# A change to a kernel

A Trainium2 kernel in raw Bass. Each change is traced through the code before it is run; then its result is given, and at the end why.

## The inputs

From the reference program:

~~~python
D_MODEL = 1024
BATCH = 1
SEQ = 1024
DEPTH = 1
DEC_BATCH = 1
DEC_SEQ = 1024
PAST_LEN = 128
MIX_WIDTH = D_MODEL
ATTN_WIDTH = MIX_WIDTH // 2
POOL_WIDTH = MIX_WIDTH - ATTN_WIDTH
HEAD_DIM = 64
N_HEADS = ATTN_WIDTH // HEAD_DIM
N_KV_HEADS = 2
GQA_GROUP = N_HEADS // N_KV_HEADS
KV_WIDTH = N_KV_HEADS * HEAD_DIM
ROT_PAIRS = HEAD_DIM // 4
ROPE_THETA = 10000.0
GRID_W = 64
Q_BLOCK = 128
POOL_WINDOWS = (2, 4, 8, 16)
N_POOL_GROUPS = len(POOL_WINDOWS)
POOL_GROUP_W = POOL_WIDTH // N_POOL_GROUPS
IN_WIDTH = ATTN_WIDTH + 2 * KV_WIDTH + POOL_WIDTH
N_EXPERTS = 16
CAPACITY_FACTOR = 2
D_FF = 2048
LN_EPS = 1e-5
RMS_EPS = 1e-6
ALPHA = (2.0 * DEPTH) ** 0.25
BETA = (8.0 * DEPTH) ** -0.25
kernel_name = "hybrid_attn_pool_ec_moe_encoder"
_drawn_inputs = setup_inputs
def setup_inputs(seed: int = 0) -> dict:
    key = jax.random.key(seed)
    ks = jax.random.split(key, 20)
    f32 = jnp.float32
    nrm = lambda k, shape, s: jax.random.normal(k, shape, f32) * s
    return {
        "x_prompt": jax.random.normal(ks[0], (BATCH, SEQ, D_MODEL), f32),
        "x_sample": jax.random.normal(ks[1], (DEC_BATCH, DEC_SEQ, D_MODEL), f32),
        "ln_in_g": 1.0 + nrm(ks[2], (D_MODEL,), 0.02),
        "ln_in_b": nrm(ks[3], (D_MODEL,), 0.02),
        "w_in": nrm(ks[4], (DEPTH, D_MODEL, IN_WIDTH), D_MODEL ** -0.5),
        "q_norm_g": 1.0 + nrm(ks[5], (DEPTH, HEAD_DIM), 0.02),
        "k_norm_g": 1.0 + nrm(ks[6], (DEPTH, HEAD_DIM), 0.02),
        "w_pool": nrm(ks[7], (DEPTH, N_POOL_GROUPS, POOL_GROUP_W, POOL_GROUP_W), POOL_GROUP_W ** -0.5),
        "pool_scale": 1.0 + nrm(ks[8], (DEPTH, POOL_WIDTH), 0.02),
        "w_out": nrm(ks[9], (DEPTH, MIX_WIDTH, D_MODEL), BETA * MIX_WIDTH ** -0.5),
        "ln1_g": 1.0 + nrm(ks[10], (DEPTH, D_MODEL), 0.02),
        "ln1_b": nrm(ks[11], (DEPTH, D_MODEL), 0.02),
        "w_router": nrm(ks[12], (DEPTH, D_MODEL, N_EXPERTS), D_MODEL ** -0.5),
        "w_gate": nrm(ks[13], (DEPTH, N_EXPERTS, D_MODEL, D_FF), D_MODEL ** -0.5),
        "w_up": nrm(ks[14], (DEPTH, N_EXPERTS, D_MODEL, D_FF), D_MODEL ** -0.5),
        "w_down": nrm(ks[15], (DEPTH, N_EXPERTS, D_FF, D_MODEL), BETA * D_FF ** -0.5),
        "ln2_g": 1.0 + nrm(ks[16], (DEPTH, D_MODEL), 0.02),
        "ln2_b": nrm(ks[17], (DEPTH, D_MODEL), 0.02),
    }
def setup_inputs(seed=0):
    import zlib
    import numpy as np
    out = dict(_drawn_inputs(seed))
    spreads = {}
    factors = {'ln_in_b': 2.867,
     'q_norm_g': 8.0,
     'k_norm_g': 8.0,
     'pool_scale': 7.677,
     'ln1_g': 2.688,
     'ln1_b': 2.755,
     'ln2_g': 2.855,
     'ln2_b': 2.874}
    for name, (base, spread) in spreads.items():
        noise = np.random.default_rng([zlib.crc32(name.encode()), seed]).standard_normal(out[name].shape)
        drawn = base * np.exp(spread * noise) if base else spread * noise
        out[name] = __import__('jax').numpy.asarray(drawn.astype(out[name].dtype))
    for name, factor in factors.items():
        out[name] = (out[name] * factor).astype(out[name].dtype)
    return out
~~~

## The kernel

This version passes the check below. Parts that the changes do not touch are left out, as marked.

~~~python
import numpy as np
from contextlib import ExitStack
import concourse.bass as bass
from concourse import mybir
def encoder_layer(nc, x, ln_in_g, ln_in_b, w_in, qk_gain, w_pool, pool_scale, w_out, ln1_g, ln1_b, w_router,
                  w_gate, w_up, w_down, ln2_g, ln2_b, rope_cos, rope_sin, pool_edge, eye, out):
    f32, f32r, u32 = mybir.dt.float32, mybir.dt.float32r, mybir.dt.uint32
    ALU, ACT, AX = mybir.AluOpType, mybir.ActivationFunctionType, mybir.AxisListType
    P = 128
    TOK, D = x.shape
    GROUPS = 2
    SEQ = TOK // GROUPS
    KD = D // P
    HD = 64
    HEADS, KVH = 8, 2
# ... lines 16 to 20 left out
    PAD = max(WINDOWS) // 2
    NW = len(WINDOWS)
    E, _, F = w_gate.shape
    KF = F // P
    CAP = 2 * SEQ // E
    LN_EPS, RMS_EPS, ALPHA = 1e-5, 1e-6, 2.0 ** 0.25
    TILES = TOK // P
    GT = SEQ // P
    def dram(name, shape, dt=f32):
        return nc.dram_tensor(name, shape, dt, kind="Internal").ap()
# ... lines 31 to 37 stand in the diff
    ctx = ExitStack()
    with ctx:
        def sem(name):
            return ctx.enter_context(nc.semaphore(name))
        def alloc(stack):
# ... lines 43 to 52 stand in the diff
            body(0, True, False)
            with eng.Fori(1, n - 1) as i:
                body(i, False, False)
            body(n - 1, False, True)
        sb = alloc(ctx)
# ... lines 58 to 67 left out
        sb, pb = alloc(sa), palloc(sa)
        PAIRS = TILES // 2
# ... lines 70 to 83 left out
        qkv = sb("qkv", [P, 2, KVH, KVC])
# ... lines 85 to 93 left out
        sb = alloc(keep)
        SLOTS = KVH * GROUPS
        QH = HEADS // KVH
        QC = QH * HD
        PAIR_H = QH // 2
        mix_at = sb("mix_at", [P, KVH, PAIR_H, TOK])
        mix_pl = sb("mix_pl", [P, NW, TOK])
        sB = ExitStack()
        sb, pb = alloc(sB), palloc(sB)
# ... lines 103 to 113 stand in the diff
        prob = sb("prob", [P, 2, SEQ])
        pt_h = sb("pt_h", [P, 2, GT, QB], f32r)
        pt_l = sb("pt_l", [P, 2, GT, QB], f32r)
        o_hl = sb("o_hl", [P, 2, QB])
        at_tok = sb("at_tok", [P, GT, 2 * HD])
        nmax = sb("nmax", [P, 2])
        rsum = sb("rsum", [P, 2 * GT])
        rinv = sb("rinv", [P, 2 * GT])
        ident_r = sb("ident_r", [P, P], f32r)
# ... lines 123 to 129 left out
        ps_s = [pb(f"ps_s{i}", [P, SEQ]) for i in range(2)]
        ps_t = [pb(f"ps_t{i}", [P, 4, P]) for i in range(2)]
        ps_pv = pb("ps_pv", [P, 512])
        ps_m = pb("ps_m", [P, 4, P])
        sB.close()
        sc = ExitStack()
        sb, pb = alloc(sc), palloc(sc)
# ... lines 137 to 163 left out
        sb, pb = alloc(se), palloc(se)
# ... lines 165 to 180 left out
        GOFF = 32
# ... lines 182 to 205 left out
        scat = [sem(f"scat{g}") for g in range(GROUPS)]
        sf = ExitStack()
        sb = alloc(sf)
        FR = 4
# ... lines 210 to 222 left out
        def used(e, c):
            if c < NUP:
                return gu_done, KF * e + 2 * (c // 2) + 2
# ... lines 226 to 233 stand in the diff
        m_full, m_free = sem("m_full"), sem("m_free")
        u_in, m_ready, pm_done, pl_ready = sem("u_in"), sem("m_ready"), sem("pm_done"), sem("pl_ready")
        pool_self = sem("pool_self")
# ... lines 237 to 263 stand in the diff
        win_hi, win_lo = sem("win_hi"), sem("win_lo")
        var_ready, sd_ready, xln_ready = sem("var_ready"), sem("sd_ready"), sem("xln_ready")
        xln_st = [sem(f"xln_st{i}") for i in range(2)]
        xt_done, xt_hi, xt_lo = sem("xt_done"), sem("xt_hi"), sem("xt_lo")
        q_done, kv_done, u_done = sem("q_done"), sem("kv_done"), sem("u_done")
        ss_ready, rms_sd = sem("ss_ready"), sem("rms_sd")
# ... lines 270 to 276 stand in the diff
        block = ctx.enter_context(nc.Block())
        @block.sync
        def _(sp):
            sp.dma_start(xin[:, 0, :], x[0:P, :]).then_inc(x_in[0], 16)
            sp.dma_start(xin[:, 1, :], x[P:2 * P, :]).then_inc(x_in[1], 16)
            for dst, src in ((ident[:, :], eye), (gain_b[:, 0, :], ln_in_g), (gain_b[:, 1, :], ln_in_b),
# ... lines 283 to 285 left out
                sp.dma_start(dst, src).then_inc(const_in, 16)
            for k in range(KD):
                if k >= RAW:
# ... lines 289 to 295 stand in the diff
                    rows = [bass.ds(at(sp, j * (2 * P) + k * P), P) for k in range(4)] if not (last_b and hf == 1) else \
                        [bass.ds(j * (2 * P) + k * P, P) for k in range(2)]
                    for tt in range(2):
                        sp.wait_ge(xln_ready, 2 * j + tt + 1)
                        sp.dma_start(xln_d[rows[tt], :], xln[:, tt, :]).then_inc(xln_st[tt], 16)
                        if not (last_b and hf == 1):
                            sp.dma_start(xin[:, tt, :], x[rows[2 + tt], :]).then_inc(x_in[tt], 16)
                    for tt in range(2):
                        sp.wait_ge(v_ready, 2 * j + tt + 1)
# ... lines 305 to 317 stand in the diff
                             (edge_t[:, :, :, :], pool_edge.rearrange("p (w s n) -> p w s n", w=NW, s=2)),
# ... lines 319 to 333 stand in the diff
                sp.dma_start(dst, src).then_inc(c_const, 16)
            for k in range(KM):
# ... lines 336 to 340 left out
            def stage_c(b, first, last_b):
                rows = [bass.ds(at(sp, (2 * b + k) * P), P) for k in range(2 if last_b else 4)]
                for sl in range(2):
                    i = 2 * b + sl
                    if not last_b:
                        sp.wait_ge(r_ready, 2 * i + 2)
                        sp.dma_start(res[:, sl, :], xln_d[rows[2 + sl], :]).then_inc(res_in[sl], 16)
                    sp.wait_ge(h_ready, i + 1)
                    sp.dma_start(h_d[rows[sl], :], hid[:, sl, :]).then_inc(h_st[sl], 16)
                    sp.wait_ge(acc_ready, i + 1)
                    sp.dma_start(acc_d[rows[sl], :], acc[:, sl, :]).then_inc(acc_st[sl], 16)
# ... lines 352 to 388 left out
        def _(pe):
            def stage_a(b, first, last_b):
                for hf in range(2):
# ... lines 392 to 404 left out
                    for tt in range(2):
# ... lines 406 to 408 left out
                        for ps, c0, c1, done in ((ps_q, 0, AW, q_done), (ps_kv, AW, QKVW, kv_done)):
# ... lines 410 to 412 left out
                            for k in range(KD):
# ... lines 414 to 417 left out
                                for n, (a, w) in enumerate(((xt_h, win_h), (xt_h, win_l), (xt_l, win_h))):
                                    last = nc.tensor.matmul(ps[:, 0:c1 - c0], a[:, hf, k, t], w[:, k, c0:c1],
                                                            start=k == 0 and n == 0, stop=k == KD - 1 and n == 2)
                            last.then_inc(done, 1)
                    for cp in range(2):
                        if not start:
                            pe.wait_ge(u_ready, 2 * j - 1 + cp)
                        for c in range(2):
                            c0 = QKVW + (2 * cp + c) * P
                            for k in range(KD):
                                for n, (w, a) in enumerate(((win_h, xt_h), (win_h, xt_l), (win_l, xt_h))):
                                    last = nc.tensor.matmul(ps_u[cp][:, c, :], w[:, k, c0:c0 + P], a[:, hf, k, :],
                                                            start=k == 0 and n == 0, stop=k == KD - 1 and n == 2)
                        last.then_inc(u_done, 1)
            steps(pe, PAIRS // 2, stage_a)
# ... lines 433 to 468 stand in the diff
                        if not (first and t == 0):
                            pe.wait_ge(pt_lo, 2 * (NSTEP * s + t) + r - 1)
                        for c in range(4):
                            k = 4 * r + c
                            last = nc.tensor.transpose(ps_t[r][:, c, :], prob[:, t % 2, k * P:(k + 1) * P], ident[:, :])
                        last.then_inc(t_done, 1)
# ... lines 475 to 481 stand in the diff
                        for n, pt in enumerate((pt_h, pt_l)):
                            last = nc.tensor.matmul(ps_pv[:, 0:QB], v_hl[:, k, :], pt[:, b % 2, k, :],
                                                    start=k == 0 and n == 0, stop=k == GT - 1 and n == 1)
                    last.then_inc(pv_done, 1)
                def add_halves(b):
                    pe.wait_ge(o_ready, NQB * s + b + 1)
                    m_turn(("add", b))
                    for c in range(2):
                        last = nc.tensor.matmul(ps_m[:, c, 0:HD], o_hl[:, b % 2, c * P:(c + 1) * P], ident2[:, :],
                                                start=True, stop=True)
                    last.then_inc(m_full, 1)
                def back(b):
                    m_turn(("back", b))
                    for c in range(2):
# ... lines 496 to 520 stand in the diff
                if n >= 2:
                    pe.wait_ge(pl_ready, n - 1)
                for c in range(SEQ // 512):
                    last = nc.tensor.matmul(ps_s[n % 2][:, c * 512:(c + 1) * 512], wp_sb[:, w, :],
                                            mix_pl[:, w, g * SEQ + c * 512:g * SEQ + (c + 1) * 512], start=True, stop=True)
                last.then_inc(pm_done, 1)
            stage_end(pe, 2)
            pe.wait_ge(c_const, 48)
            def out_proj(i, sl, c, start, first_tile):
# ... lines 530 to 533 left out
                for k in range(KM):
                    if first_tile and c == 0:
                        pe.wait_ge(wo_lo, k + 1)
                    cols = slice(c * 512, (c + 1) * 512)
                    for n, (a, w) in enumerate(((mx_h, wo_h), (mx_h, wo_l), (mx_l, wo_h))):
                        last = nc.tensor.matmul(ps_o[sl][:, cols], a[:, sl, k, :], w[:, k, cols],
                                                start=k == 0 and n == 0, stop=k == KM - 1 and n == 2)
                last.then_inc(o_done, 1)
# ... lines 542 to 635 left out
        def _(act):
            act.wait_ge(eps_set, 1)
            def ln_in_sd(j):
                for tt in range(2):
                    act.wait_ge(var_ready, 2 * j + tt + 1)
                    nc.scalar.activation(sd[:, tt, :], mv[:, tt, 1:2], ACT.Sqrt, bias=eps[:, 0:1]).then_inc(sd_ready, 1)
            def stage_a(b, first, last_b):
                for hf in range(2):
                    j = 2 * b + hf
                    start = first and hf == 0
                    for tt in range(2):
# ... lines 647 to 650 left out
                        nc.scalar.activation(xt_h[:, hf, :, tt * P:(tt + 1) * P], ps_xt[tt][:, :, :], ACT.Copy).then_inc(xt_hi, 1)
                    for tt in range(2):
# ... lines 653 to 655 left out
                            act.wait_ge(ss_ready, i)
                        nc.scalar.activation(sq[:, 0:AW], ps_q[:, :], ACT.Square)
# ... lines 658 to 664 stand in the diff
                        nc.scalar.activation(rn[:, tt, 0:HEADS + KVH], ss[:, tt, 0:HEADS + KVH], ACT.Sqrt,
                                             bias=eps[:, 1:2], scale=1.0 / HD).then_inc(rms_sd, 1)
                    if not (last_b and hf == 1):
                        ln_in_sd(j + 1)
                    row = at(act, j * (2 * P))
                    for cp in range(2):
# ... lines 671 to 673 left out
                        nc.scalar.activation(ust[:, hf, 2 * cp:2 * cp + 2, :], ps_u[cp][:, :, :], ACT.Copy).then_inc(u_ready, 1)
                    act.wait_ge(u_ready, 2 * j + 2)
                    act.dma_start(ut_d[:, :, bass.ds(row, 2 * P)].rearrange("w p t -> p w t"),
                                  ust[:, hf, :, :]).then_inc(u_st[hf], 16)
            ln_in_sd(0)
            for k in range(KD):
                act.wait_ge(win_in[k % RAW], 16 * (k // RAW + 1))
                nc.scalar.activation(win_h[:, k, :], win_raw[:, k % RAW, :], ACT.Copy).then_inc(win_hi, 1)
# ... lines 682 to 712 stand in the diff
                        act.wait_ge(t_done, 2 * (NSTEP * s + t) + r + 1)
                        if t % 2 == 0 and r == 0 and not (first and b < 2):
# ... lines 715 to 750 stand in the diff
                act.wait_ge(b_const, 80)
                nc.scalar.activation(mix_pl[:, w, g * SEQ:(g + 1) * SEQ], ps_s[n % 2][:, :], ACT.Identity,
                                     scale=psc[:, w:w + 1]).then_inc(pl_ready, 1)
            stage_end(act, 2)
            def mix_hi(i, sl, start):
                if not start:
                    act.wait_ge(o_done, 2 * i - 2)
                cols = bass.ds(at(act, i * P), P)
                nc.scalar.activation(mx_h[:, sl, 0:NW, :], mix_at.rearrange("p v j t -> p (v j) t")[:, :, cols], ACT.Copy)
                nc.scalar.activation(mx_h[:, sl, NW:KM, :], mix_pl[:, :, cols], ACT.Copy).then_inc(mx_hi, 1)
            mix_hi(0, 0, True)
            for k in range(KM):
                act.wait_ge(wo_in[k % 2], 16 * (k // 2 + 1))
                nc.scalar.activation(wo_h[:, k, :], wo_raw[:, k % 2, :], ACT.Copy).then_inc(wo_hi, 1)
            def logit_copy(i):
                act.wait_ge(l_done, i + 1)
                nc.scalar.activation(logits[:, bass.ds(i, 1), :], ps_l[:, 0:E].unsqueeze(1), ACT.Copy).then_inc(l_ready, 1)
            def ht_copy(i, start):
# ... lines 769 to 771 left out
                nc.scalar.activation(ht[:, :, :], ps_ht[:, :, :], ACT.Copy).then_inc(ht_ready, 1)
# ... lines 773 to 835 left out
        def _(dve):
# ... lines 837 to 863 left out
            def stage_a(b, first, last_b):
                for hf in range(2):
                    j = 2 * b + hf
                    start = first and hf == 0
                    for tt in range(2):
                        i = 2 * j + tt
                        dve.wait_ge(xt_hi, i + 1)
                        nc.vector.tensor_tensor(xt_l[:, hf, :, tt * P:(tt + 1) * P], ps_xt[tt][:, :, :],
                                                xt_h[:, hf, :, tt * P:(tt + 1) * P].bitcast(f32), ALU.subtract).then_inc(xt_lo, 1)
                    for tt in range(2):
# ... lines 874 to 876 left out
                        nc.vector.reduce_sum(ss[:, tt, 0:H], sq[:, :].rearrange("p (h c) -> p h c", c=HD), axis=AX.X).then_inc(ss_ready, 1)
# ... lines 878 to 885 left out
                        nc.vector.tensor_tensor(qn[:, tt, AW:QKW].rearrange("p (h c) -> p h c", c=HD),
                                                ps_kv[:, 0:KVW].rearrange("p (h c) -> p h c", c=HD),
                                                rn[:, tt, HEADS:H].unsqueeze(2).to_broadcast([P, KVH, HD]),
# ... lines 889 to 893 left out
            ln_in_apply(0, True)
            for k in range(KD):
# ... lines 896 to 913 stand in the diff
                        dve.wait_ge(pt_hi, 2 * (NSTEP * s + t) + r + 1)
# ... lines 915 to 938 stand in the diff
                dve.wait_ge(mx_hi, i + 1)
                nc.vector.tensor_tensor(mx_l[:, sl, 0:NW, :], mix_at.rearrange("p v j t -> p (v j) t")[:, :, cols],
                                        mx_h[:, sl, 0:NW, :].bitcast(f32), ALU.subtract)
                nc.vector.tensor_tensor(mx_l[:, sl, NW:KM, :], mix_pl[:, :, cols],
                                        mx_h[:, sl, NW:KM, :].bitcast(f32), ALU.subtract).then_inc(mx_lo, 1)
            mix_lo(0, 0)
            for k in range(KM):
                dve.wait_ge(wo_hi, k + 1)
                nc.vector.tensor_tensor(wo_l[:, k, :], wo_raw[:, k % 2, :], wo_h[:, k, :].bitcast(f32),
                                        ALU.subtract).then_inc(wo_lo, 1)
# ... lines 949 to 1065 left out
        def _(pool):
            pool.wait_ge(const_in, 96)
            def stage_a(b, first, last_b):
                for hf in range(2):
                    j = 2 * b + hf
                    start = first and hf == 0
                    for tt in range(2):
# ... lines 1073 to 1080 left out
                        for s in range(2):
                            sn = sin_t[:, bass.ds(i, 1), :].rearrange("p t (a s c) -> p t a s c", s=2, c=16)[:, :, :, s, :]
# ... lines 1083 to 1085 left out
                        cs = cos_t[:, bass.ds(i, 1), :]
                        nc.gpsimd.tensor_tensor(qn3, qn3, cs.to_broadcast([P, H, HD]), ALU.mult)
# ... lines 1088 to 1094 stand in the diff
                                                           rot[:, c0:c1].rearrange("p (v c) -> p v c", v=KVH), ALU.add)
                        last.then_inc(roped, 1)
            steps(pool, PAIRS // 2, stage_a)
            stage_end(pool, 1)
            nc.gpsimd.memset(upad[:, 0:PAD], 0.0)
            nc.gpsimd.memset(upad[:, PAD + SEQ:], 0.0)
            def split_q(n):
                s, h = divmod(n, QH)
# ... lines 1103 to 1109 stand in the diff
                nc.gpsimd.tensor_tensor(q_hl[:, n % 2, :, HD:P], q, q_hl[:, n % 2, :, 0:HD].bitcast(f32),
                                        ALU.subtract).then_inc(q_split, 1)
            def pool_window(n):
                g, w = divmod(n, NW)
                if n:
                    pool.wait_ge(m_ready, n)
                pool.dma_start(upad[:, PAD:PAD + SEQ], ut_d[w, :, g * SEQ:(g + 1) * SEQ]).then_inc(u_in, 16)
                pool.wait_ge(u_in, 16 * n + 16)
                src, n_in, width = upad, SEQ + 2 * PAD, 1
                for k in range(w + 1):
# ... lines 1120 to 1123 left out
                    src, width = dst, 2 * width
# ... lines 1125 to 1191 left out
    rows = lambda v: np.ascontiguousarray(np.broadcast_to(v, (128, v.shape[-1])))
# ... lines 1193 to 1195 left out
    col = np.tile(np.arange(grid_w), seq // grid_w).astype(np.float32)[:, None] * inv.astype(np.float32)
# ... lines 1197 to 1229 left out
~~~

## The check

Each version is built for the chip and then run in the instruction-level simulator with its race detector on. The run must end, and the outputs must be finite and agree with the reference within bounds. A version can fail by a data race, a semaphore race, a deadlock, NaN or inf, wrong values, a read of memory that it has not written, or a refusal by the build. The simulator fills memory that was never written with NaN and refuses most reads of bytes that still belong to an earlier tile.

## Change 1, to the kernel above

~~~diff
--- before.py
+++ after.py
@@ -31,7 +31,8 @@
     xln_d = dram("xln_d", (TOK, D))
     KVC = AW // KVH + 2 * HD
     q_d = dram("q_d", (KVH * TOK, AW // KVH))
-    kv_d = dram("kv_d", (KVH * TOK, 2 * HD))
+    k_d = dram("k_d", (KVH * TOK, HD))
+    v_d = dram("v_d", (KVH * TOK, HD))
     ut_d = dram("ut_d", (NW, P, TOK))
     h_d = dram("h_d", (TOK, D))
     acc_d = dram("acc_d", (TOK, D))
@@ -43,10 +44,6 @@
             return lambda name, shape, dt=f32: stack.enter_context(nc.sbuf_tensor(name, shape, dt))
         def palloc(stack):
             return lambda name, shape, dt=f32: stack.enter_context(nc.psum_tensor(name, shape, dt))
-        def some_steps(eng, n, body):
-            body(0, True)
-            with eng.Fori(1, n) as i:
-                body(i, False)
         def at(eng, value):
             return value if isinstance(value, int) else eng.snap(value)
         def steps(eng, n, body):
@@ -103,11 +100,12 @@
         QB = 2 * P
         NQB = QH * SEQ // QB
         q_raw = sb("q_raw", [P, GT, QC])
-        kv_raw = sb("kv_raw", [P, GT, 2 * HD])
+        k_raw = sb("k_raw", [P, GT, HD])
+        v_raw = sb("v_raw", [P, GT, HD])
         kd_h = sb("kd_h", [P, GT, P], f32r)
         kd_l = sb("kd_l", [P, GT, P], f32r)
-        kt_h = sb("kt_h", [P, SEQ], f32r)
-        kt_l = sb("kt_l", [P, SEQ], f32r)
+        kt_h = sb("kt_h", [P, 2 * SEQ], f32r)
+        kt_l = sb("kt_l", [P, 2 * SEQ], f32r)
         v_hl = sb("v_hl", [P, GT, P], f32r)
         q_hl = sb("q_hl", [P, 2, GT, P], f32r)
         qt_hl = sb("qt_hl", [P, 2, SEQ], f32r)
@@ -226,8 +224,8 @@
             return dn_done, (KF // 2) * e + (c - NUP) + 1
         stage_over = sem("stage_over")
         ident_ready = sem("ident_ready")
-        b_const, q_in, kv_in = sem("b_const"), sem("q_in"), sem("kv_in")
-        k_hi, kv_split = sem("k_hi"), sem("kv_split")
+        b_const, q_in, k_in, v_in = sem("b_const"), sem("q_in"), sem("k_in"), sem("v_in")
+        k_hi, k_split, v_hi, v_split = sem("k_hi"), sem("k_split"), sem("v_hi"), sem("v_split")
         q_split = sem("q_split")
         s_done, max_ready, exp_ready, t_done = sem("s_done"), sem("max_ready"), sem("exp_ready"), sem("t_done")
         pt_hi, pt_lo, pv_done, o_ready = sem("pt_hi"), sem("pt_lo"), sem("pv_done"), sem("o_ready")
@@ -237,27 +235,41 @@
         def stage_end(eng, n):
             eng.drain().then_inc(stage_over, 1)
             eng.wait_ge(stage_over, 5 * n)
-        turns = [("K", 0, r) for r in range(GT // 4)] + [("K", 1, r) for r in range(GT // 4)]
-        turns += [("Q", 0, r) for r in range(GT // 4)]
         NSTEP = QH * GT
+        k_turn_at = {6: (0, 0), 8: (0, 1), 22: (1, 0), 24: (1, 1)}
         q_turn_at = {3: 0, 5: 1}
-        def after_step(t):
-            pv = t // 2 - 1 if t % 2 == 0 and 2 <= t <= NSTEP else None
-            add = (t - 3) // 2 if t % 2 == 1 and 3 <= t <= NSTEP + 1 else None
-            back = (t - 4) // 2 if t % 2 == 0 and 4 <= t <= NSTEP + 2 else None
+        def before_step(t, last):
+            found = []
+            if t in k_turn_at and not last:
+                found.append(("K", *k_turn_at[t]))
+            if t < NSTEP and t % GT in q_turn_at and not (last and t // GT + 1 == QH):
+                found.append(("Q", (t // GT + 1) % QH, q_turn_at[t % GT]))
+            return found
+        def after_step(t, start):
+            pv = t // 2 - 1 if t % 2 == 0 else None
+            add = (t - 3) // 2 if t % 2 == 1 else None
+            back = (t - 4) // 2 if t % 2 == 0 and t >= 2 else None
             if back is not None and (back // (NQB // QH)) % 2 == 0:
                 back = None
-            return pv, add, back
-        for t in range(NSTEP + 3):
-            pv, add, back = after_step(t)
-            if t < NSTEP and t % GT in q_turn_at and t // GT + 1 < QH:
-                turns.append(("Q", t // GT + 1, q_turn_at[t % GT]))
-            if add is not None:
-                turns.append(("add", add))
-            if back is not None:
-                turns.append(("back", back))
-        turn = {what: n for n, what in enumerate(turns)}
-        TURNS = len(turns)
+            return tuple(None if b is not None and (b < 0 and start or b >= NQB) else b for b in (pv, add, back))
+        def turns_of(last):
+            found = []
+            for t in range(NSTEP + (3 if last else 0)):
+                found += before_step(t, last)
+                _, add, back = after_step(t, False)
+                found += [("add", add)] if add is not None else []
+                found += [("back", back)] if back is not None else []
+            return {what: n for n, what in enumerate(found)}
+        turn_mid, turn_last = turns_of(False), turns_of(True)
+        TURNS = len(turn_mid)
+        first_turns = [("K", 0, 0), ("K", 0, 1), ("K", 1, 0), ("K", 1, 1), ("Q", 0, 0), ("Q", 0, 1)]
+        TURN0 = len(first_turns) - 2
+        def turn_no(s, last, what):
+            return TURNS * s + TURN0 + (turn_last if last else turn_mid)[what]
+        def q_turn(s, first, last, h):
+            if h == 0:
+                return len(first_turns) - 1 if first else turn_no(s - 1, False, ("Q", 0, 1))
+            return turn_no(s, last, ("Q", h, 1))
         const_in = sem("const_in")
         x_in = [sem(f"x_in{i}") for i in range(2)]
         win_in = [sem(f"win_in{i}") for i in range(RAW)]
@@ -270,7 +282,8 @@
         qn_ready, v_ready, roped = sem("qn_ready"), sem("v_ready"), sem("roped")
         u_ready = sem("u_ready")
         q_st = [sem(f"q_st{i}") for i in range(2)]
-        kv_st = [sem(f"kv_st{i}") for i in range(2)]
+        k_st = [sem(f"k_st{i}") for i in range(2)]
+        v_st = [sem(f"v_st{i}") for i in range(2)]
         u_st = [sem(f"u_st{i}") for i in range(2)]
         eps_set = sem("eps_set")
         stage_a_read = sem("stage_a_read")
@@ -289,7 +302,8 @@
                     sp.wait_ge(win_lo, k - RAW + 1)
                 sp.dma_start(win_raw[:, k % RAW, :], w_in[k * P:(k + 1) * P, :]).then_inc(win_in[k % RAW], 16)
             q_t = q_d.rearrange("(v t) c -> v t c", v=KVH)
-            kv_t = kv_d.rearrange("(v t) c -> v t c", v=KVH)
+            k_t = k_d.rearrange("(v t) c -> v t c", v=KVH)
+            v_t = v_d.rearrange("(v t) c -> v t c", v=KVH)
             def stage_a(b, first, last_b):
                 for hf in range(2):
                     j = 2 * b + hf
@@ -305,13 +319,16 @@
                         sp.wait_ge(roped, 2 * j + tt + 1)
                         sp.dma_start(q_t[:, rows[tt], :].rearrange("v p c -> p v c"),
                                      qkv[:, tt, :, 0:KVC - 2 * HD]).then_inc(q_st[tt], 16)
-                        sp.dma_start(kv_t[:, rows[tt], :].rearrange("v p c -> p v c"),
-                                     qkv[:, tt, :, KVC - 2 * HD:KVC]).then_inc(kv_st[tt], 16)
+                        sp.dma_start(k_t[:, rows[tt], :].rearrange("v p c -> p v c"),
+                                     qkv[:, tt, :, KVC - 2 * HD:KVC - HD]).then_inc(k_st[tt], 16)
+                        sp.dma_start(v_t[:, rows[tt], :].rearrange("v p c -> p v c"),
+                                     qkv[:, tt, :, KVC - HD:KVC]).then_inc(v_st[tt], 16)
             steps(sp, PAIRS // 2, stage_a)
             for tt in range(2):
                 sp.wait_ge(xln_st[tt], 16 * PAIRS)
                 sp.wait_ge(q_st[tt], 16 * PAIRS)
-                sp.wait_ge(kv_st[tt], 16 * PAIRS)
+                sp.wait_ge(k_st[tt], 16 * PAIRS)
+                sp.wait_ge(v_st[tt], 16 * PAIRS)
                 sp.wait_ge(u_st[tt], 8 * PAIRS)
             stage_end(sp, 1)
             for dst, src in ((ident2[0:HD, :], eye[0:HD, 0:HD]), (ident2[HD:P, :], eye[0:HD, 0:HD]),
@@ -319,15 +336,30 @@
                              (wp_sb[:, :, :], w_pool.rearrange("w c d -> c w d")),
                              (psc[:, :], pool_scale)):
                 sp.dma_start(dst, src).then_inc(b_const, 16)
-            def stage_b(s, first):
+            def load_k(s, first):
                 rows = bass.ds(at(sp, s * SEQ), SEQ)
                 if not first:
-                    sp.wait_ge(kv_split, 4 * s)
-                sp.dma_start(kv_raw[:, :, :], kv_d[rows, :].rearrange("(t p) c -> p t c", p=P)).then_inc(kv_in, 16)
+                    sp.wait_ge(k_split, 2 * s)
+                sp.dma_start(k_raw[:, :, :], k_d[rows, :].rearrange("(t p) c -> p t c", p=P)).then_inc(k_in, 16)
+            def load_v(s, first):
+                rows = bass.ds(at(sp, s * SEQ), SEQ)
+                if not first:
+                    sp.wait_ge(v_split, s)
+                sp.dma_start(v_raw[:, :, :], v_d[rows, :].rearrange("(t p) c -> p t c", p=P)).then_inc(v_in, 16)
+            def load_q(s, first):
+                rows = bass.ds(at(sp, s * SEQ), SEQ)
                 if not first:
                     sp.wait_ge(q_split, QH * s)
                 sp.dma_start(q_raw[:, :, :], q_d[rows, :].rearrange("(t p) c -> p t c", p=P)).then_inc(q_in, 16)
-            some_steps(sp, SLOTS, stage_b)
+            load_k(0, True)
+            load_q(0, True)
+            load_v(0, True)
+            def stage_b(s, first, last_s):
+                if not last_s:
+                    load_k(s + 1, False)
+                    load_v(s + 1, False)
+                    load_q(s + 1, False)
+            steps(sp, SLOTS, stage_b)
             stage_end(sp, 2)
             for dst, src in ((wr_sb[:, :, :], w_router.rearrange("(k p) e -> p k e", p=P)),
                              (gain_b[:, 0, :], ln1_g), (gain_b[:, 1, :], ln1_b)):
@@ -433,36 +465,42 @@
             stage_end(pe, 1)
             pe.wait_ge(b_const, 80)
             pe.wait_ge(ident_ready, 1)
-            def stage_b(s, first):
+            def through_m(number, what, s):
+                if what[0] == "K":
+                    _, lo, r = what
+                    src = (kd_h, kd_l)[lo]
+                    pe.wait_ge(k_split, 2 * s + 2)
+                else:
+                    _, h, r = what
+                    src = q_hl[:, h % 2, :, :]
+                    pe.wait_ge(q_split, QH * s + h + 1)
+                if not isinstance(number, int) or number > 0:
+                    pe.wait_ge(m_free, number)
+                for c in range(4):
+                    last = nc.tensor.transpose(ps_m[:, c, :].bitcast(f32r), src[:, 4 * r + c, :], ident_r[:, :])
+                last.then_inc(m_full, 1)
+            def scores(s, t, kt_at, early, q_number):
+                h = t // GT
+                if t % GT == 0:
+                    pe.wait_ge(m_free, q_number + 1)
+                if not early:
+                    pe.wait_ge(exp_ready, NSTEP * s + t - 1)
+                q = qt_hl[:, h % 2, (t % GT) * P:(t % GT + 1) * P]
+                for c in range(SEQ // 512):
+                    k = bass.ds(kt_at + c * 512, 512)
+                    cols = slice(c * 512, (c + 1) * 512)
+                    nc.tensor.matmul(ps_s[t % 2][:, cols], q, kt_h[:, k], start=True, stop=False)
+                    last = nc.tensor.matmul(ps_s[t % 2][:, cols], q, kt_l[:, k], start=False, stop=True)
+                last.then_inc(s_done, 1)
+            for n, what in enumerate(first_turns):
+                through_m(n, what, 0)
+            scores(0, 0, 0, True, q_turn(0, True, False, 0))
+            scores(0, 1, 0, True, None)
+            def stage_b(s, first, last_s):
+                here = at(pe, (s % 2) * SEQ)
+                there = at(pe, SEQ - (s % 2) * SEQ)
                 def m_turn(what):
-                    n = turn[what]
-                    if not (first and n == 0):
-                        pe.wait_ge(m_free, TURNS * s + n)
-                pe.wait_ge(kv_split, 4 * s + 2)
-                for lo, kd in enumerate((kd_h, kd_l)):
-                    for r in range(GT // 4):
-                        m_turn(("K", lo, r))
-                        for c in range(4):
-                            last = nc.tensor.transpose(ps_m[:, c, :].bitcast(f32r), kd[:, 4 * r + c, :], ident_r[:, :])
-                        last.then_inc(m_full, 1)
-                def q_transposes(h, r):
-                    pe.wait_ge(q_split, QH * s + h + 1)
-                    m_turn(("Q", h, r))
-                    for c in range(4):
-                        last = nc.tensor.transpose(ps_m[:, c, :].bitcast(f32r), q_hl[:, h % 2, 4 * r + c, :], ident_r[:, :])
-                    last.then_inc(m_full, 1)
-                def scores(t):
-                    h = t // GT
-                    if t % GT == 0:
-                        pe.wait_ge(m_free, TURNS * s + turn[("Q", h, 1)] + 1)
-                    if not (first and t < 2):
-                        pe.wait_ge(exp_ready, NSTEP * s + t - 1)
-                    q = qt_hl[:, h % 2, (t % GT) * P:(t % GT + 1) * P]
-                    for c in range(SEQ // 512):
-                        cols = slice(c * 512, (c + 1) * 512)
-                        nc.tensor.matmul(ps_s[t % 2][:, cols], q, kt_h[:, cols], start=True, stop=False)
-                        last = nc.tensor.matmul(ps_s[t % 2][:, cols], q, kt_l[:, cols], start=False, stop=True)
-                    last.then_inc(s_done, 1)
+                    pe.wait_ge(m_free, turn_no(s, last_s, what))
                 def transposes(t):
                     pe.wait_ge(exp_ready, NSTEP * s + t + 1)
                     for r in range(2):
@@ -475,7 +513,7 @@
                 def values(b):
                     pe.wait_ge(pt_lo, 2 * (NSTEP * s + 2 * b + 2))
                     if b == 0:
-                        pe.wait_ge(kv_split, 4 * s + 4)
+                        pe.wait_ge(v_split, s + 1)
                     if not (first and b == 0):
                         pe.wait_ge(o_ready, NQB * s + b)
                     for k in range(GT):
@@ -496,25 +534,24 @@
                         i = (2 * b + c) % GT
                         last = nc.tensor.transpose(ps_m[:, c, :], at_tok[:, i, :], ident[:, :])
                     last.then_inc(m_full, 1)
-                for r in range(2):
-                    q_transposes(0, r)
-                scores(0)
-                scores(1)
-                for t in range(NSTEP + 3):
+                for t in range(NSTEP + (3 if last_s else 0)):
                     if t < NSTEP:
                         if t + 2 < NSTEP:
-                            scores(t + 2)
+                            scores(s, t + 2, here, False, q_turn(s, first, last_s, (t + 2) // GT))
+                        elif not last_s:
+                            scores(s + 1, t + 2 - NSTEP, there, False, q_turn(s + 1, False, None, 0))
+                        for what in before_step(t, last_s):
+                            ahead = what[0] == "K" or what[1] == 0
+                            through_m(turn_no(s, last_s, what), what, s + 1 if ahead else s)
                         transposes(t)
-                        if t % GT in q_turn_at and t // GT + 1 < QH:
-                            q_transposes(t // GT + 1, q_turn_at[t % GT])
-                    pv, add, bk = after_step(t)
+                    pv, add, bk = after_step(t, first)
                     if pv is not None:
                         values(pv)
                     if add is not None:
                         add_halves(add)
                     if bk is not None:
                         back(bk)
-            some_steps(pe, SLOTS, stage_b)
+            steps(pe, SLOTS, stage_b)
             for n in range(GROUPS * NW):
                 g, w = divmod(n, NW)
                 pe.wait_ge(m_ready, n + 1)
@@ -658,7 +695,7 @@
                         act.wait_ge(kv_done, i + 1)
                         nc.scalar.activation(sq[:, AW:QKW], ps_kv[:, 0:KVW], ACT.Square)
                         if not start:
-                            act.wait_ge(kv_st[tt], 16 * j)
+                            act.wait_ge(v_st[tt], 16 * j)
                         nc.scalar.activation(qkv[:, tt, :, KVC - HD:KVC],
                                              ps_kv[:, KVW:2 * KVW].rearrange("p (v c) -> p v c", c=HD), ACT.Copy).then_inc(v_ready, 1)
                         act.wait_ge(ss_ready, i + 1)
@@ -682,31 +719,40 @@
             steps(act, PAIRS // 2, stage_a)
             stage_end(act, 1)
             nc.scalar.activation(ident_r[:, :], ident[:, :], ACT.Copy).then_inc(ident_ready, 1)
-            def stage_b(s, first):
-                act.wait_ge(kv_in, 16 * s + 16)
+            def k_hi_copy(s):
+                act.wait_ge(k_in, 16 * s + 16)
+                for d in range(2):
+                    last = nc.scalar.activation(kd_h[:, :, d * HD:(d + 1) * HD], k_raw[:, :, :], ACT.Copy)
+                last.then_inc(k_hi, 1)
+            def v_hi_copy(s, first):
+                act.wait_ge(v_in, 16 * s + 16)
                 if not first:
                     act.wait_ge(pv_done, NQB * s)
-                for d in range(2):
-                    last = nc.scalar.activation(kd_h[:, :, d * HD:(d + 1) * HD], kv_raw[:, :, 0:HD], ACT.Copy)
-                last.then_inc(k_hi, 1)
-                nc.scalar.activation(v_hl[:, :, 0:HD], kv_raw[:, :, HD:2 * HD], ACT.Copy).then_inc(k_hi, 1)
-                def full(what):
-                    act.wait_ge(m_full, TURNS * s + turn[what] + 1)
-                for lo, kt in enumerate((kt_h, kt_l)):
-                    for r in range(2):
-                        full(("K", lo, r))
-                        nc.scalar.activation(kt[:, r * 512:(r + 1) * 512], ps_m[:, :, :].bitcast(f32), ACT.Copy).then_inc(m_free, 1)
-                def q_copy(h, r):
-                    full(("Q", h, r))
-                    nc.scalar.activation(qt_hl[:, h % 2, r * 512:(r + 1) * 512], ps_m[:, :, :].bitcast(f32), ACT.Copy,
-                                         scale=HD ** -0.5).then_inc(m_free, 1)
-                def exp(t):
-                    act.wait_ge(max_ready, NSTEP * s + t + 1)
-                    if not (first and t < 2):
-                        act.wait_ge(t_done, 2 * (NSTEP * s + t - 1))
-                    i = t % (2 * GT)
-                    nc.scalar.activation(prob[:, t % 2, :], ps_s[t % 2][:, :], ACT.Exp, bias=nmax[:, t % 2:t % 2 + 1],
-                                         accum_out=rsum[:, i:i + 1]).then_inc(exp_ready, 1)
+                nc.scalar.activation(v_hl[:, :, 0:HD], v_raw[:, :, :], ACT.Copy).then_inc(v_hi, 1)
+            def from_m(number, what, kt_at):
+                act.wait_ge(m_full, number + 1)
+                src = ps_m[:, :, :].rearrange("p c t -> p (c t)")
+                if what[0] == "K":
+                    _, lo, r = what
+                    nc.scalar.activation((kt_h, kt_l)[lo][:, bass.ds(kt_at + r * 512, 512)], src, ACT.Copy).then_inc(m_free, 1)
+                else:
+                    _, h, r = what
+                    last = nc.scalar.activation(qt_hl[:, h % 2, r * 512:(r + 1) * 512], src, ACT.Copy, scale=HD ** -0.5)
+                    last.then_inc(m_free, 1)
+            def exp(s, t, early):
+                act.wait_ge(max_ready, NSTEP * s + t + 1)
+                if not early:
+                    act.wait_ge(t_done, 2 * (NSTEP * s + t - 1))
+                i = t % (2 * GT)
+                nc.scalar.activation(prob[:, t % 2, :], ps_s[t % 2][:, :], ACT.Exp, bias=nmax[:, t % 2:t % 2 + 1],
+                                     accum_out=rsum[:, i:i + 1]).then_inc(exp_ready, 1)
+            k_hi_copy(0)
+            for n, what in enumerate(first_turns):
+                from_m(n, what, 0)
+            v_hi_copy(0, True)
+            exp(0, 0, True)
+            exp(0, 1, True)
+            def stage_b(s, first, last_s):
                 def hi(t):
                     b = t // 2
                     for r in range(2):
@@ -715,36 +761,34 @@
                             act.wait_ge(pv_done, NQB * s + b - 1)
                         nc.scalar.activation(pt_h[:, b % 2, 4 * r:4 * r + 4, (t % 2) * P:(t % 2 + 1) * P],
                                              ps_t[r][:, :, :], ACT.Copy).then_inc(pt_hi, 1)
-                for r in range(2):
-                    q_copy(0, r)
-                exp(0)
-                exp(1)
-                if not first:
-                    col = at(act, s * SEQ + (s // 2) * SEQ * (PAIR_H - 1) * GROUPS)
-                else:
-                    col = 0
+                there = at(act, SEQ - (s % 2) * SEQ)
+                col = at(act, s * SEQ + (s // 2) * (2 * SEQ))
+                col_before = 0 if first else at(act, s * SEQ - SEQ + ((s - 1) // 2) * (2 * SEQ))
                 mix = mix_at.rearrange("p v j t -> p (v j t)")
-                for t in range(NSTEP + 3):
+                for t in range(NSTEP + (3 if last_s else 0)):
                     if t < NSTEP:
+                        for what in before_step(t, last_s):
+                            from_m(turn_no(s, last_s, what), what, there)
                         hi(t)
                         if t + 2 < NSTEP:
-                            exp(t + 2)
-                        if t % GT in q_turn_at and t // GT + 1 < QH:
-                            q_copy(t // GT + 1, q_turn_at[t % GT])
-                    pv, add, bk = after_step(t)
+                            exp(s, t + 2, False)
+                        elif not last_s:
+                            exp(s + 1, t + 2 - NSTEP, False)
+                        if t == 3 and not last_s:
+                            k_hi_copy(s + 1)
+                    pv, add, bk = after_step(t, first)
                     if pv is not None:
                         act.wait_ge(pv_done, NQB * s + pv + 1)
-                        if not (first and pv < 2):
-                            act.wait_ge(m_full, TURNS * s + (turn[("add", pv - 2)] if pv >= 2 else
-                                                             turn[("add", NQB - 2 + pv)] - TURNS) + 1)
                         nc.scalar.activation(o_hl[:, pv % 2, :], ps_pv[:, 0:QB], ACT.Copy).then_inc(o_ready, 1)
+                        if pv == -1:
+                            v_hi_copy(s, False)
                     if bk is not None:
-                        full(("back", bk))
-                        pair, qb = divmod(bk, 2 * GT // 2)
+                        act.wait_ge(m_full, turn_no(s, last_s, ("back", bk)) + 1)
+                        pair, qb = divmod(bk % NQB, GT)
                         off = pair * TOK + (qb % (GT // 2)) * QB
-                        nc.scalar.activation(mix[:, bass.ds(col + off, QB)],
+                        nc.scalar.activation(mix[:, bass.ds((col if bk >= 0 else col_before) + off, QB)],
                                              ps_m[:, 0:2, :].rearrange("p c t -> p (c t)"), ACT.Copy).then_inc(m_free, 1)
-            some_steps(act, SLOTS, stage_b)
+            steps(act, SLOTS, stage_b)
             for n in range(GROUPS * NW):
                 g, w = divmod(n, NW)
                 act.wait_ge(pm_done, n + 1)
@@ -896,18 +940,24 @@
                 split_w(k)
             steps(dve, PAIRS // 2, stage_a)
             stage_end(dve, 1)
-            def stage_b(s, first):
-                dve.wait_ge(k_hi, 2 * s + 1)
+            def k_lo_sub(s):
+                dve.wait_ge(k_hi, s + 1)
                 for d in range(2):
-                    nc.vector.tensor_tensor(kd_l[:, :, d * HD:(d + 1) * HD], kv_raw[:, :, 0:HD],
-                                            kd_h[:, :, d * HD:(d + 1) * HD].bitcast(f32), ALU.subtract).then_inc(kv_split, 1)
-                dve.wait_ge(k_hi, 2 * s + 2)
-                nc.vector.tensor_tensor(v_hl[:, :, HD:2 * HD], kv_raw[:, :, HD:2 * HD],
-                                        v_hl[:, :, 0:HD].bitcast(f32), ALU.subtract).then_inc(kv_split, 2)
-                def row_max(t):
-                    dve.wait_ge(s_done, NSTEP * s + t + 1)
-                    nc.vector.reduce_max(nmax[:, t % 2:t % 2 + 1], ps_s[t % 2][:, :], axis=AX.X,
-                                         negate=True).then_inc(max_ready, 1)
+                    nc.vector.tensor_tensor(kd_l[:, :, d * HD:(d + 1) * HD], k_raw[:, :, :],
+                                            kd_h[:, :, d * HD:(d + 1) * HD].bitcast(f32), ALU.subtract).then_inc(k_split, 1)
+            def v_lo_sub(s):
+                dve.wait_ge(v_hi, s + 1)
+                nc.vector.tensor_tensor(v_hl[:, :, HD:2 * HD], v_raw[:, :, :], v_hl[:, :, 0:HD].bitcast(f32),
+                                        ALU.subtract).then_inc(v_split, 1)
+            def row_max(s, t):
+                dve.wait_ge(s_done, NSTEP * s + t + 1)
+                nc.vector.reduce_max(nmax[:, t % 2:t % 2 + 1], ps_s[t % 2][:, :], axis=AX.X,
+                                     negate=True).then_inc(max_ready, 1)
+            k_lo_sub(0)
+            row_max(0, 0)
+            row_max(0, 1)
+            v_lo_sub(0)
+            def stage_b(s, first, last_s):
                 def lo(t):
                     b = t // 2
                     for r in range(2):
@@ -915,24 +965,28 @@
                         cols = slice((t % 2) * P, (t % 2 + 1) * P)
                         nc.vector.tensor_tensor(pt_l[:, b % 2, 4 * r:4 * r + 4, cols], ps_t[r][:, :, :],
                                                 pt_h[:, b % 2, 4 * r:4 * r + 4, cols].bitcast(f32), ALU.subtract).then_inc(pt_lo, 1)
-                row_max(0)
-                row_max(1)
-                for t in range(NSTEP + 3):
+                for t in range(NSTEP + (3 if last_s else 0)):
                     if t < NSTEP:
                         if t + 2 < NSTEP:
-                            row_max(t + 2)
+                            row_max(s, t + 2)
+                        elif not last_s:
+                            row_max(s + 1, t + 2 - NSTEP)
                         lo(t)
-                    _, add, _ = after_step(t)
+                        if t == 1 and not first:
+                            v_lo_sub(s)
+                        if t == 4 and not last_s:
+                            k_lo_sub(s + 1)
+                    _, add, _ = after_step(t, first)
                     if add is not None:
-                        h, i = add // (GT // 2), (2 * add) % GT
+                        h, i = (add % NQB) // (GT // 2), (2 * add) % GT
                         j = (2 * add) % (2 * GT)
                         nc.vector.reciprocal(rinv[:, j:j + 2], rsum[:, j:j + 2])
                         dve.drain()
-                        dve.wait_ge(m_full, TURNS * s + turn[("add", add)] + 1)
+                        dve.wait_ge(m_full, turn_no(s, last_s, ("add", add)) + 1)
                         nc.vector.tensor_tensor(at_tok[:, i:i + 2, (h % 2) * HD:(h % 2 + 1) * HD], ps_m[:, 0:2, 0:HD],
                                                 rinv[:, j:j + 2].unsqueeze(2).to_broadcast([P, 2, HD]),
                                                 ALU.mult).then_inc(m_free, 1)
-            some_steps(dve, SLOTS, stage_b)
+            steps(dve, SLOTS, stage_b)
             stage_end(dve, 2)
             def mix_lo(i, sl):
                 cols = bass.ds(at(dve, i * P), P)
@@ -1088,7 +1142,7 @@
                         pool.drain()
                         if not start:
                             pool.wait_ge(q_st[tt], 16 * j)
-                            pool.wait_ge(kv_st[tt], 16 * j)
+                            pool.wait_ge(k_st[tt], 16 * j)
                         for dst, c0, c1 in ((qkv[:, tt, :, 0:AW // KVH], 0, AW),
                                             (qkv[:, tt, :, AW // KVH:AW // KVH + HD], AW, QKW)):
                             last = nc.gpsimd.tensor_tensor(dst, qn[:, tt, c0:c1].rearrange("p (v c) -> p v c", v=KVH),
@@ -1103,7 +1157,7 @@
                 pool.wait_ge(q_in, 16 * s + 16)
                 if n >= 2:
                     s2, h2 = divmod(n - 2, QH)
-                    pool.wait_ge(m_full, TURNS * s2 + turn[("Q", h2, 1)] + 1)
+                    pool.wait_ge(m_full, q_turn(s2, s2 == 0, s2 == SLOTS - 1, h2) + 1)
                 q = q_raw[:, :, h * HD:(h + 1) * HD]
                 nc.gpsimd.tensor_copy(q_hl[:, n % 2, :, 0:HD], q)
                 pool.drain()
~~~

### Trace

1. Hunks in order.
- DRAM: `kv_d` becomes `k_d` and `v_d`. `some_steps` goes, and `steps` (first, last flags) is used instead.
- SBUF: `kv_raw` becomes `k_raw`, `v_raw`; `kt_h`, `kt_l` double to `[P, 2 * SEQ]`.
- Semaphores: `kv_in`, `kv_split`, `kv_st` split in two; `v_hi` is new.
- Turn bookkeeping for `ps_m`: `before_step`, `after_step`, `turns_of`, `TURNS`, `TURN0`, `q_turn`; a slot's tail now runs in the next slot's first steps.
- SP: separate K and V stores, then loads one slot ahead.
- PE: `through_m`, `scores` with a `kt` offset, next slot's K and Q turns inside the loop.
- ACT: K and V copies hoisted, the `o_hl` wait on `m_full` removed, `col_before` added.
- DVE: `k_lo_sub`, `v_lo_sub`, `row_max` across slots.
- Pool: `k_st` wait, and `q_turn` in `split_q`.

2. Constants: TOK = 2048, SEQ = 1024, GT = 8, QH = 4, NSTEP = 32, QB = 256, NQB = 16, SLOTS = 4. `steps` runs slot 0, a loop over slots 1 and 2, then slot 3 as last.

3. Stage A stores. Each `tt` issues one K store and one V store per `j`. ACT waits `v_st[tt], 16 * j` before rewriting V; Pool waits `q_st` and `k_st` before rewriting Q and K. Each semaphore has one DMA per `j`, and SP waits for 16 * PAIRS before `stage_end`. These separate columns have separate guards.

4. Loads. `load_k(s + 1)` waits `k_split >= 2(s+1)`, which both subtractions of slot s provide; those follow ACT's reads through `k_hi`. `load_v(s + 1)` waits `v_split >= s + 1`, reached at DVE's t = 1 of slot s. `load_q(s + 1)` waits for four splits per slot. Could SP's order hang? K for slot 1 is requested before V's wait, and K for slot 2 is only needed from t = 3 of slot 1. No cycle appears.

5. Turn numbers. In `turn_mid`, t = 1 gives `("add", -1)` index 0 and t = 2 gives `("back", -1)` index 1. Slot 0 skips both because `b < 0 and start`. Its first in-loop turn is Q(1,0) at t = 3, index 2, number 4 + 2 = 6, exactly after six `first_turns`. Slot 1 starts at TURNS + 4 with add(-1). PE, ACT and DVE use the same table, so `m_full` and `m_free` agree. Slot 3 uses `turn_last` on the same base.

6. K ahead. ACT at t = 3 of slot 0 runs `k_hi_copy(1)`, DVE at t = 4 runs `k_lo_sub(1)` bringing `k_split` to 4, PE at t = 6 waits 2 * 1 + 2 = 4. ACT writes `there` = 1024 while scores read `here` = 0. In slot 1 the halves swap; the old scores in that half precede on PE the transposes whose `m_full` ACT awaits. `kd_h` and `kd_l` are rewritten after the prior slot's K turns at t = 24 were awaited in `m_full`. The K path is ordered.

7. Q ahead. Q(0,0) and Q(0,1) fall at t = 27 and 29; `scores(s + 1, 0)` is issued at t = 30 and waits for `q_turn(s + 1, False, None, 0)`, which is slot s's Q(0,1), plus one. Half 0 of `qt_hl` was last read by h = 2, issued by t = 21. Pool's `split_q` names the same turns.

8. Removed ACT wait before `o_hl`. For pv = b, could add(b - 2) still read that half? add(b - 2) is issued at t = 2b - 1 and values(b) at t = 2b + 2. The Trainium skill's TensorE page says matmuls start and complete in program order. Independently, values(b) waits for `pt_lo` from DVE's lo(2b + 1), after DVE waited on `m_full` for add(b - 2). ACT's `pv_done` wait therefore carries the order.

9. V. ACT copies V after `pv == -1`, having waited for `pv_done >= 16s`; DVE subtracts at t = 1; values(0) at t = 2 waits `v_split, s + 1`. The previous slot's last use of `v_hl` is values(-1) at t = 0, ahead of the copy.

10. Is every block of a slot carried over? In the old schedule block b has pv at t = 2b + 2, add at 2b + 3 and back at 2b + 4.
- Block 14: pv at 30, add at 31, back at 32.
- Block 15: pv at 32, add at 33, back at 34.
A slot that is not last now ends at t = 31, so 32, 33, 34 become 0, 1, 2 of the next slot. There t = 0 gives pv = -1 and t = 1 gives add = -1, both block 15. At t = 2, back = -1 is block 15 again.
Block 14's back belongs to t = 0, where (0 - 4) // 2 = -2.

11. Does `after_step(0, False)` produce it? The line is `back = (t - 4) // 2 if t % 2 == 0 and t >= 2 else None`. At t = 0 it gives None. `TURN0 = len(first_turns) - 2` likewise counts two carried turns, one add and one back. PE and ACT both take `bk` from this function, so both skip it and no semaphore gets stuck.

12. Is back(14) needed? The filter drops b with `(b // 4) % 2 == 0`; 14 // 4 = 3 is odd, so it is kept. Its output is pair 1, qb = 6, off = TOK + 2 * 256. back(6) writes pair 0 there, and back(12), back(13), back(15) write other 256-column pieces. In slot 3, t = 32 does yield back = 14. For slots 0, 1 and 2 nothing printed writes these 256 columns of pair 1.

13. First reader: `mix_hi` reads `mix_at` for all pairs at 128 columns per tile. Slot 0's hole is pair 1, tokens 512 to 767, so tiles 4 and 5 read it; slot 1's hole is tokens 1536 to 1791 of the same kv head, slot 2's tokens 512 to 767 of the second. `mix_at` is allocated after stage A, and no printed line clears it. The bytes are unwritten under that name, whether filled with NaN or left by an earlier tensor.

14. Remaining places. `col_before` at slot 2 is 1024, matching slot 1; at slot 3 it is 2048 + 2048 = 4096 = PAIR_H * TOK, matching slot 2. `rsum` holds 16 columns while exp is at most a few steps ahead of add. SBUF grows by 8 KiB per partition for `kt`; the rest of the total is left out.

15. Weighing. The semaphore schedule closes without a cycle or race in the printed lines. The missing back(14) in three slots is certain on every schedule. It should surface in stage C as a read of never-written `mix_at` bytes; if the simulator lets it pass, NaN or stale values would follow. An SBUF overflow from the larger `kt` is only possible.

Verdict before the run: it reads memory that it has not written, or goes out of bounds (chance of passing: 4 in 100).

### Result

The version read memory that it had not written, or went out of bounds.

~~~text
RuntimeError: Attempt to read data for sbuf tensor mix_at (id: 32) accessed memory that's potentially conflicting with
  - win_h (line 44, 
~~~

## Trying a fix

Steps 10 to 13 found it: the omitted back(14) leaves holes in `mix_at`. The message refuses a read of `mix_at` (id 32) over bytes still belonging to stage A's `win_h`; the text after "line 44," is cut. Both the guard and the carried-turn count need mending.

~~~diff
--- before.py
+++ after.py
@@ -249,5 +249,5 @@
             pv = t // 2 - 1 if t % 2 == 0 else None
             add = (t - 3) // 2 if t % 2 == 1 else None
-            back = (t - 4) // 2 if t % 2 == 0 and t >= 2 else None
+            back = (t - 4) // 2 if t % 2 == 0 else None
             if back is not None and (back // (NQB // QH)) % 2 == 0:
                 back = None
@@ -264,5 +264,5 @@
         TURNS = len(turn_mid)
         first_turns = [("K", 0, 0), ("K", 0, 1), ("K", 1, 0), ("K", 1, 1), ("Q", 0, 0), ("Q", 0, 1)]
-        TURN0 = len(first_turns) - 2
+        TURN0 = len(first_turns) - 3
         def turn_no(s, last, what):
             return TURNS * s + TURN0 + (turn_last if last else turn_mid)[what]
~~~

At t = 0, back becomes -2, passes the odd-pair filter, and maps to block 14 through `bk % NQB` and `col_before`. Slot 0 now skips three carried turns, so Q(1,0) has index 3 and number 3 + 3 = 6, as needed; later slots remain contiguous. PE's turn wait covers DVE's add(14). No space is added. The remaining risk is a later race or wrong value that the refused read hid. Chance of passing: 90 in 100.

The patched version passed the check.

The run bears out both edits together; neither was tested alone, and the patched version was not run on a chip. The patch cures the fault: block 14's `back` now runs at t = 0 of slots 1 to 3, and at t = 32 of slot 3 for that slot itself. The carried tail and early loads stay. `turns_of`, PE and ACT share `after_step`, so no other printed place needs mending.

## Why change 1 failed

The deciding rule is the check's: most reads of bytes that still belong to an earlier tensor are refused, and the result shows it enforced. Before the change each slot ran t = 0 to 34 itself, so t = 32 gave block 14 its `back` and every column had a writer. By the code a chip would be harmed: stale bytes would enter the output projection as data (not run).

The trace in hindsight. The verdict before the run was right. Steps 10 to 12 decided it.

Step 4 has one false detail: "reached at DVE's t = 1 of slot s". That holds for slots 1 to 3; `v_lo_sub(0)` runs before the loop, so `v_split` reaches 1 there. Step 9's "DVE subtracts at t = 1" and its copy after `pv == -1` have the same exception: slot 0 copies and subtracts V before the loop. There `v_in`, `v_hi` and `v_split` still order the load, the copy, the subtraction and values(0).

Step 6's K turns "at t = 24" likewise have an exception: slot 0's own K turns are among `first_turns`, before the loop, and are awaited there.

Step 13 left open whether the bytes were NaN or an earlier tensor's; the message settles it in favour of an earlier tensor. Step 15's possible SBUF overflow, a total that rested on left-out lines, did not occur: this version was built and ran, and the patched version keeps the same doubled `kt_h` and `kt_l`.

To carry over. When a loop's tail steps are folded into the next trip, list every old tail step (here t = 32, 33, 34), map each to its new t, and check that every guard lets its block through and that the turn offset counts every turn among them.
